# Down projection rewritten: accumulation steps of the conv-out and FFN-down matmuls issued as pairs of 64-row half products in a new bank order

A Trainium2 kernel in Tile, reviewed for correctness before it was run.

## The reference

~~~python
import jax, jax.numpy as jnp
from jax import lax
import numpy as np
D_MODEL = 1024
BATCH = 1
SEQ = 512
DEPTH = 2
N_CONV_LAYERS = DEPTH // 2
N_ATTN_LAYERS = DEPTH - N_CONV_LAYERS
CONV_WIDTH = 3
HEAD_DIM = 64
N_HEADS = D_MODEL // HEAD_DIM
BRANCHES = ((128, 1), (512, 4), (2048, 16))
N_BRANCHES = len(BRANCHES)
Q_WIDTH = N_BRANCHES * N_HEADS * HEAD_DIM
D_FF = -(-8 * D_MODEL // (3 * 256)) * 256
ROPE_THETA = 10000.0
RMS_EPS = 1e-6
NEG_INF = -1e30
kernel_name = "yoco_shortconv_dilated_attention_trunk"
def rms_norm(x, g):
    xf = x.astype(jnp.float32)
    y = xf * lax.rsqrt(jnp.mean(xf * xf, axis=-1, keepdims=True) + RMS_EPS)
    return (y * g.astype(jnp.float32)).astype(x.dtype)
def rope(t, positions):
    half = HEAD_DIM // 2
    inv_freq = ROPE_THETA ** (-jnp.arange(half, dtype=jnp.float32) / half)
    ang = positions.astype(jnp.float32)[..., None] * inv_freq
    cos = jnp.cos(ang)[:, :, None, :]
    sin = jnp.sin(ang)[:, :, None, :]
    t1 = t[..., :half].astype(jnp.float32)
    t2 = t[..., half:].astype(jnp.float32)
    out = jnp.concatenate([t1 * cos - t2 * sin, t2 * cos + t1 * sin], axis=-1)
    return out.astype(t.dtype)
def short_conv_mixer(x, w_in, conv_w, w_out):
    b_gate, c_gate, h = jnp.split(x @ w_in, 3, axis=-1)
    u = c_gate * h
    rhs = conv_w[:, None, :].astype(u.dtype)
    conv = lax.conv_general_dilated(
        u, rhs, window_strides=(1,), padding=[(CONV_WIDTH - 1, 0)],
        dimension_numbers=("NWC", "WIO", "NWC"), feature_group_count=u.shape[-1])
    return (b_gate * conv) @ w_out
def swiglu(x, w_gate_up, w_down):
    g, u = jnp.split(x @ w_gate_up, 2, axis=-1)
    return (jax.nn.silu(g) * u) @ w_down
def dilated_branch(q, k, v, window, dilation):
    band = window // dilation
    B, S, H, Dh = q.shape
    chunk = dilation * band
    Sp = -(-S // chunk) * chunk
    nb = Sp // chunk
    pad = ((0, 0), (0, Sp - S), (0, 0), (0, 0))
    def to_blocks(t):
        t = jnp.pad(t, pad).reshape(B, nb, band, dilation, H, Dh)
        return t.transpose(0, 3, 4, 1, 2, 5)
    def with_prev(t):
        prev = jnp.pad(t, ((0, 0), (0, 0), (0, 0), (1, 0), (0, 0), (0, 0)))[:, :, :, :-1]
        return jnp.concatenate([prev, t], axis=4)
    qb = to_blocks(q * (HEAD_DIM ** -0.5))
    kk = with_prev(to_blocks(k))
    vv = with_prev(to_blocks(v))
    s = jnp.einsum("brhnqd,brhnkd->brhnqk", qb, kk).astype(jnp.float32)
    qi = jnp.arange(band)[:, None]
    kj = jnp.arange(2 * band)[None, :]
    dist = qi + band - kj
    in_band = (dist >= 0) & (dist <= band)
    has_prev = (kj >= band)[None] | (jnp.arange(nb)[:, None, None] > 0)
    mask = in_band[None] & has_prev
    s = jnp.where(mask, s, NEG_INF)
    m = jnp.max(s, axis=-1)
    p = jnp.exp(s - m[..., None])
    l = jnp.sum(p, axis=-1)
    o = jnp.einsum("brhnqk,brhnkd->brhnqd", p, vv.astype(jnp.float32)) / l[..., None]
    lse = m + jnp.log(l)
    o = o.transpose(0, 3, 4, 1, 2, 5).reshape(B, Sp, H, Dh)[:, :S]
    lse = lse.transpose(0, 3, 4, 1, 2).reshape(B, Sp, H)[:, :S]
    return o, lse
def dilated_attention_mixer(x, positions, k_sh, v_sh, w_q, w_o):
    B, S, _ = x.shape
    q = (x @ w_q).reshape(B, S, N_BRANCHES * N_HEADS, HEAD_DIM)
    q = rope(q, positions).reshape(B, S, N_BRANCHES, N_HEADS, HEAD_DIM)
    outs, lses = [], []
    for g, (window, dilation) in enumerate(BRANCHES):
        o, lse = dilated_branch(q[:, :, g], k_sh[:, :, g], v_sh[:, :, g], window, dilation)
        outs.append(o)
        lses.append(lse)
    wts = jax.nn.softmax(jnp.stack(lses, axis=0), axis=0)
    o = jnp.einsum("gbsh,gbshd->bshd", wts, jnp.stack(outs, axis=0))
    return o.astype(x.dtype).reshape(B, S, N_HEADS * HEAD_DIM) @ w_o
def shared_kv(h, positions, kv_norm, w_kv):
    B, S, _ = h.shape
    kv = (rms_norm(h, kv_norm) @ w_kv).reshape(B, S, 2, N_BRANCHES * N_HEADS, HEAD_DIM)
    k = rope(kv[:, :, 0], positions).reshape(B, S, N_BRANCHES, N_HEADS, HEAD_DIM)
    v = kv[:, :, 1].reshape(B, S, N_BRANCHES, N_HEADS, HEAD_DIM)
    return k, v
def setup_inputs(seed: int = 0) -> dict:
    key = jax.random.key(seed)
    ks = jax.random.split(key, 20)
    f32 = jnp.float32
    def w(k, shape, fan_in):
        return jax.random.normal(k, shape, f32) * (fan_in ** -0.5)
    def gain(k, shape):
        return 1.0 + 0.05 * jax.random.normal(k, shape, f32)
    x = jax.random.normal(ks[0], (BATCH, SEQ, D_MODEL), f32)
    offset = jax.random.randint(ks[1], (BATCH, 1), 0, 4096, dtype=jnp.int32)
    positions = offset + jnp.arange(SEQ, dtype=jnp.int32)[None, :]
    nA, nB = N_CONV_LAYERS, N_ATTN_LAYERS
    return {
        "x": x,
        "positions": positions,
        "mix_norm_pre": gain(ks[2], (DEPTH, D_MODEL)),
        "mix_norm_post": gain(ks[3], (DEPTH, D_MODEL)),
        "ffn_norm_pre": gain(ks[4], (DEPTH, D_MODEL)),
        "ffn_norm_post": gain(ks[5], (DEPTH, D_MODEL)),
        "ffn_w_gate_up": w(ks[6], (DEPTH, D_MODEL, 2 * D_FF), D_MODEL),
        "ffn_w_down": w(ks[7], (DEPTH, D_FF, D_MODEL), D_FF),
        "conv_w_in": w(ks[8], (nA, D_MODEL, 3 * D_MODEL), D_MODEL),
        "conv_w": w(ks[9], (nA, CONV_WIDTH, D_MODEL), CONV_WIDTH),
        "conv_w_out": w(ks[10], (nA, D_MODEL, D_MODEL), D_MODEL),
        "kv_norm": gain(ks[11], (D_MODEL,)),
        "w_kv": w(ks[12], (D_MODEL, 2 * Q_WIDTH), D_MODEL),
        "w_q": w(ks[13], (nB, D_MODEL, Q_WIDTH), D_MODEL),
        "w_o": w(ks[14], (nB, N_HEADS * HEAD_DIM, D_MODEL), N_HEADS * HEAD_DIM),
    }
def reference(x, positions, mix_norm_pre, mix_norm_post, ffn_norm_pre, ffn_norm_post,
              ffn_w_gate_up, ffn_w_down, conv_w_in, conv_w, conv_w_out,
              kv_norm, w_kv, w_q, w_o):
    h = x
    for layer in range(DEPTH):
        if layer == N_CONV_LAYERS:
            k_sh, v_sh = shared_kv(h, positions, kv_norm, w_kv)
        hn = rms_norm(h, mix_norm_pre[layer])
        if layer < N_CONV_LAYERS:
            y = short_conv_mixer(hn, conv_w_in[layer], conv_w[layer], conv_w_out[layer])
        else:
            j = layer - N_CONV_LAYERS
            y = dilated_attention_mixer(hn, positions, k_sh, v_sh, w_q[j], w_o[j])
        h = h + rms_norm(y, mix_norm_post[layer])
        f = swiglu(rms_norm(h, ffn_norm_pre[layer]), ffn_w_gate_up[layer], ffn_w_down[layer])
        h = h + rms_norm(f, ffn_norm_post[layer])
    return h
_drawn_inputs = setup_inputs
def setup_inputs(seed=0):
    import zlib
    import numpy as np
    out = dict(_drawn_inputs(seed))
    spreads = {}
    factors = {}
    for name, (base, spread) in spreads.items():
        noise = np.random.default_rng([zlib.crc32(name.encode()), seed]).standard_normal(out[name].shape)
        drawn = base * np.exp(spread * noise) if base else spread * noise
        out[name] = __import__('jax').numpy.asarray(drawn.astype(out[name].dtype))
    for name, factor in factors.items():
        out[name] = (out[name] * factor).astype(out[name].dtype)
    return out
~~~

## The kernel before

This version passed the check below.

~~~python
from contextlib import ExitStack, contextmanager, nullcontext
import concourse.bass as bass
import concourse.tile as tile
from concourse import mybir
from concourse._compat import with_exitstack
F32 = mybir.dt.float32
F32R = mybir.dt.float32r
BF16 = mybir.dt.bfloat16
I32 = mybir.dt.int32
U32 = mybir.dt.uint32
AF = mybir.ActivationFunctionType
ALU = mybir.AluOpType
P = 128
T = 512
NT = T // P
D = 1024
KT = D // P
DFF = 2816
NF = DFF // P
HD = 64
NH = 16
NB = 3
QW = NB * NH * HD
NG = 4
EPS = 1e-6
LINE = 256
MAGIC = 12582912.0
RS = (27.0 / 1024.0) ** (1.0 / 15.0)
PI_IN = 3.1415925
TWO_PI = (6.28125, 0.0019350051879882812, 3.0199159819573507e-07)
@with_exitstack
def trunk(
    ctx: ExitStack,
    tc: tile.TileContext,
    x: bass.AP,
    positions: bass.AP,
    mix_norm_pre: bass.AP,
    mix_norm_post: bass.AP,
    ffn_norm_pre: bass.AP,
    ffn_norm_post: bass.AP,
    ffn_w_gate_up: bass.AP,
    ffn_w_down: bass.AP,
    conv_w_in: bass.AP,
    conv_w: bass.AP,
    conv_w_out: bass.AP,
    kv_norm: bass.AP,
    w_kv: bass.AP,
    w_q: bass.AP,
    w_o: bass.AP,
    consts: bass.AP,
    out: bass.AP,
):
    nc = tc.nc
    PSUM = bass.MemoryType.PSUM
    keep = ctx.enter_context(tc.tile_pool(name="keep", bufs=1))
    wp = ctx.enter_context(tc.tile_pool(name="wp", bufs=2))
    dram = ctx.enter_context(tc.tile_pool(name="dram", bufs=2, space=bass.MemoryType.DRAM))
    psum = ctx.enter_context(tc.tile_pool(name="psum", bufs=4, space=PSUM))
    xp = [keep.tile([P, KT * T], F32R, name=n, align_bytes=LINE) for n in ("xh", "xl")]
    xh, xl = (t.rearrange("p (t k n) -> p t k n", t=NT, n=P) for t in xp)
    zh, zl = (t.rearrange("p (k r j) -> p k r j", k=KT, r=4) for t in xp)
    TJ = P // 4
    h = keep.tile([P, NT, D], F32, name="h")
    ident = keep.tile([P, P], F32, name="ident")
    cst = keep.tile([P, 576], F32, name="cst")
    invf, sgn = cst[:, 0:1], cst[:, 1:2]
    maskA, maskB = cst[:, 2:258], cst[:, 258:514]
    cos = keep.tile([P, T], F32, name="cos")
    sin = keep.tile([P, T], F32, name="sin")
    cols = keep.tile([P, 64], F32, name="cols")
    taps, gq, gkv = cols[:, 0:24], cols[:, 24:32], cols[:, 32:40]
    mhalf = keep.tile([P, 1], F32, name="mhalf")
    nc.vector.memset(mhalf, -0.5)
    def bank(tag, name):
        return psum.tile([P, T], F32, tag=tag, name=name)
    def split(hi, lo, src):
        return [nc.scalar.copy(hi, src).ins,
                nc.vector.tensor_tensor(lo, src, hi.bitcast(F32), ALU.subtract).ins]
    latest = []
    def load(src, a, b):
        raw = wp.tile([P, a, b], F32, tag="raw", name="raw")
        latest[:] = [nc.sync.dma_start(raw, src).ins]
        return raw
    def parts(src, gain=None, pool=wp, bufs=6):
        _, a, b = src.shape
        wh = pool.tile([P, a, b], F32R, tag="wh", name="wh", bufs=bufs, align_bytes=LINE)
        wl = pool.tile([P, a, b], F32R, tag="wl", name="wl", bufs=bufs, align_bytes=LINE)
        if gain is None:
            split(wh, wl, src)
            return wh, wl
        for i in range(a):
            g = gain[:, i:i + 1]
            nc.scalar.mul(wh[:, i], src[:, i], g)
            nc.vector.scalar_tensor_tensor(
                wl[:, i], src[:, i], g, wh[:, i].bitcast(F32), ALU.mult, ALU.subtract)
        return wh, wl
    def gained(raw, gain):
        return [parts(raw[:, k:k + 4], gain[:, k:k + 4]) for k in (0, 4)]
    def load_cols(w, c0):
        return load(w[:, c0:c0 + 256].rearrange("(k p) n -> p k n", p=P), KT, 256)
    traced = []
    def strict(op, *args, **kwargs):
        with tc.issue_after(traced[0]) if traced else nullcontext():
            traced[:] = [op(*args, **kwargs).ins]
    def feature_mm(jobs, t0, t1, attn, fill=None):
        outs = []
        for ps, _ in jobs:
            if attn:
                ps = ps.rearrange("p (r j) -> p r j", r=4)[:, :, t0 * TJ:t1 * TJ]
            else:
                ps = ps[:, t0 * P:t1 * P].rearrange("p (t n) -> p t n", n=P)
            outs.append(ps)
        x = [z[:, :, :, t0 * TJ:t1 * TJ] for z in (zh, zl)] if attn else [
            z[:, t0:t1].rearrange("p t k n -> p k t n") for z in (xh, xl)]
        todo = [(k, p) for k in range(KT) for p in range(3)]
        if t1 - t0 < NT:
            todo.sort(key=lambda kp: kp[1])
        for i, (k, p) in enumerate(todo):
            if fill and i == len(todo) // 2:
                fill()
            for ps, (_, w) in zip(outs, jobs):
                args = ps, w(p == 1, k), x[p == 2][:, k]
                kwargs = {"start": i == 0, "stop": i == len(todo) - 1}
                if fill:
                    strict(nc.tensor.matmul, *args, **kwargs)
                else:
                    nc.tensor.matmul(*args, **kwargs)
    @contextmanager
    def behind(marks):
        with ExitStack() as stack:
            for m in marks:
                stack.enter_context(tc.issue_after(m))
            yield
    def feature_mms(makers, between=None, attn=False, marks=((),) * 4, fill=None):
        half = NT // 2
        if between is None:
            pairs = [m() for m in makers]
            for i in range(0, len(pairs), 2):
                feature_mm(pairs[i:i + 2], 0, NT, attn, fill)
            return [ps for ps, _ in pairs]
        pairs = []
        for i in range(len(makers)):
            if i % 2 == 0:
                for m, mark in zip(makers[i:i + 2], marks[i:i + 2]):
                    with behind(mark):
                        pairs.append(m())
            feature_mm([pairs[i]], 0, half, attn)
            for f in between[i]:
                f()
        for i in range(0, len(pairs), 2):
            feature_mm(pairs[i:i + 2], half, NT, attn)
        return [ps for ps, _ in pairs]
    def makers(tag, raw, gain=None):
        ws = []
        def make(j):
            cs = slice(j * P, (j + 1) * P)
            ps = bank(tag, tag + "f")
            if gain is None:
                w = parts(raw[:, :, cs])
                return ps, lambda low, k: w[low][:, k, :]
            if not ws:
                ws.extend(gained(raw, gain))
            return ps, lambda low, k: ws[k // 4][low][:, k % 4, cs]
        return [lambda j=j: make(j) for j in range(2)]
    def token_mm(outs, ah, al, wh, wl, first, last, strictly=False):
        if strictly:
            for i, o in enumerate(outs):
                strict(nc.tensor.matmul, o, ah, wh[i], start=first, stop=False)
                strict(nc.tensor.matmul, o, ah, wl[i], start=False, stop=False)
                strict(nc.tensor.matmul, o, al, wh[i], start=False, stop=last)
            return
        for i, o in enumerate(outs):
            nc.tensor.matmul(o, ah, wh[i], start=first, stop=False)
        for i, o in enumerate(outs):
            nc.tensor.matmul(o, ah, wl[i], start=False, stop=False)
        for i, o in enumerate(outs):
            mm = nc.tensor.matmul(o, al, wh[i], start=False, stop=last)
        return mm.ins
    HALF = [slice(0, 512), slice(512, 1024)]
    def square(pool, y, ssq, junk=None):
        if junk is not None:
            return nc.vector.tensor_tensor_reduce(
                junk, y, y, 1.0 / 1024.0, 0.0, ALU.mult, ALU.add, ssq).ins
        junk = pool.tile([P, 512], BF16, tag="junk", name="junk")
        return nc.scalar.activation(
            junk, y, AF.Square, scale=1.0 / 32.0, accum_out=ssq).ins
    def rsqrt_mean(pool, ssq, tag):
        a = pool.tile([P, 1], F32, tag=tag + "a", name="a")
        nc.gpsimd.tensor_scalar(a, ssq[:, 0:1], EPS, ssq[:, 1:2], ALU.add, ALU.add)
        y = pool.tile([P, 1], F32, tag=tag + "y", name="y")
        nc.gpsimd.tensor_tensor(y, a, mhalf, ALU.pow)
        return y
    def row_gain(pool, g):
        t = pool.tile([P, D], F32, tag="grow", name="grow")
        with tc.issue_after(latest[0]):
            nc.sync.dma_start(t, g.partition_broadcast(P))
        return t
    def norm_x(pool, tt, gain, junk=(None, None), marks=None):
        ssq = pool.tile([P, 2], F32, tag="ssx", name="ssx")
        for i, c in enumerate(HALF):
            square(pool, h[:, tt, c], ssq[:, i:i + 1], junk[i])
        hn = pool.tile([P, D], F32, tag="hg", name="hn", bufs=3)
        r = rsqrt_mean(pool, ssq, "x")
        for i, c in enumerate(HALF):
            if gain is None:
                mark = nc.vector.tensor_scalar(hn[:, c], h[:, tt, c], r, None, ALU.mult)
            else:
                g = gain[i] if isinstance(gain, list) else gain[:, c]
                mark = nc.vector.scalar_tensor_tensor(
                    hn[:, c], h[:, tt, c], r, g, ALU.mult, ALU.mult)
        if marks is not None:
            marks[:] = [mark.ins]
        return hn
    def to_x(tt, hn, attn=False):
        for i, c in enumerate(HALF):
            ps = bank(("mm", "at")[i], "tr").rearrange("p (k t) -> p k t", t=P)
            for k in range(4):
                nc.tensor.transpose(ps[:, k, :], hn[:, c][:, k * P:(k + 1) * P], ident)
            ks = slice(4 * i, 4 * i + 4)
            if attn:
                js = slice(tt * TJ, tt * TJ + TJ)
                ps = ps.rearrange("p k (j r) -> p k r j", r=4)
                split(zh[:, ks, :, js], zl[:, ks, :, js], ps)
            else:
                marks = split(xh[:, tt, ks, :], xl[:, tt, ks, :], ps)
        return None if attn else marks
    class Next:
        def __init__(self, pool, ys, gpost, gpre, n=0):
            self.pool, self.ys, self.n = pool, ys, n
            self.gpost, self.gpre = (g if g is None else row_gain(pool, g) for g in (gpost, gpre))
            self.hn, self.ssq, self.yg = {}, {}, {}
            self.marks, self.added, self.normed = {}, {}, {}
        def add(self, tt, n):
            y, c = self.ys[tt][n], HALF[n]
            if n == 0:
                self.ssq[tt] = self.pool.tile([P, 2], F32, tag="ssn", name="ssn")
                self.yg[tt] = self.pool.tile([P, D], F32, tag="hg", name="yg", bufs=3)
            yg = self.yg[tt]
            marks = [square(self.pool, y, self.ssq[tt][:, n:n + 1]),
                     nc.vector.tensor_tensor(yg[:, c], y, self.gpost[:, c], ALU.mult).ins]
            if n == 1:
                self.marks[tt] = marks
                r = rsqrt_mean(self.pool, self.ssq[tt], "n")
                for c in HALF:
                    self.added[tt] = nc.vector.scalar_tensor_tensor(
                        h[:, tt, c], yg[:, c], r, h[:, tt, c], ALU.mult, ALU.add).ins
        def norm(self, tt):
            self.hn[tt] = norm_x(self.pool, tt, self.gpre, marks=self.normed.setdefault(tt, []))
        def x(self, tt):
            to_x(tt, self.hn.pop(tt), self.gpre is None)
        def after_half(self, tt, n):
            self.add(tt, n)
            if n == 1:
                self.norm(tt)
            if tt >= 2 and n == self.n:
                self.x(tt - 2)
        def rest(self):
            return {"between": [[], [lambda: self.x(2)], [], [lambda: self.x(3)]],
                    "marks": [self.marks[0]] * 2 + [[self.added[NT - 1]], self.normed[NT - 1]]}
    ahead = []
    def in_turn():
        return tc.issue_after(ahead[0]) if ahead else nullcontext()
    def down(apool, act, w, held_pool, after):
        nk = len(act)
        ys = [[bank("mm", f"y{tt}a"), bank("at", f"y{tt}b")] for tt in range(NT)]
        tail = 6
        held = []
        after = after(ys)
        def step(k, tt, a, w, ns=(0, 1)):
            ts = slice(tt * P, (tt + 1) * P)
            wh, wl = w
            return token_mm(
                [ys[tt][n] for n in ns], a[0][:, ts], a[1][:, ts],
                [wh[:, 0, HALF[n]] for n in ns], [wl[:, 0, HALF[n]] for n in ns],
                k == 0, k == nk - 1)
        for k in range(nk):
            if k % 2 == 0:
                raw = load(w[k * P:(k + 2) * P, :].rearrange("(j p) n -> p j n", p=P), 2, D)
            if k == nk - tail:
                hp = held_pool()
            if nk - tail <= k < nk - 4:
                pool, wk = hp, parts(raw[:, k % 2:k % 2 + 1, :], None, hp, tail - 4)
            else:
                pool, wk = apool, parts(raw[:, k % 2:k % 2 + 1, :])
            bufs = tail - 4 if pool is not apool else 4
            ah = pool.tile([P, T], F32R, tag="ah", name="ah", bufs=bufs, align_bytes=LINE)
            al = pool.tile([P, T], F32R, tag="al", name="al", bufs=bufs, align_bytes=LINE)
            split(ah, al, act[k])
            if k < nk - tail:
                for tt in range(NT):
                    step(k, tt, (ah, al), wk)
            else:
                held.append((k, (ah, al), wk))
        for tt in range(NT):
            for n in range(2):
                with in_turn():
                    for k, a, wk in held:
                        mark = step(k, tt, a, wk, (n,))
                    ahead[:] = [mark]
                with in_turn():
                    after.after_half(tt, n)
        return after
    def ffn(layer, pending, after):
        w = ffn_w_gate_up[layer]
        with ExitStack() as phase:
            apool = phase.enter_context(tc.tile_pool(name=f"a{layer}", bufs=4))
            act = []
            for n, bufs in ((1, NF - 12), (0, 12)):
                actp = tc.tile_pool(name=f"act{layer}{n}", bufs=1)
                stack = phase.enter_context(ExitStack())
                pool = stack.enter_context(actp)
                act = [pool.tile([P, T], F32, tag=f"act{k}", name="act")
                       for k in range(bufs)] + act
            for c in range(NF // 2):
                rg = load_cols(w, c * 256)
                ru = load_cols(w, DFF + c * 256)
                mg, mu = makers("mm", rg), makers("at", ru)
                ps = feature_mms(
                    [mg[0], mu[0], mg[1], mu[1]], **(pending.rest() if c == 0 else {}))
                for j in range(2):
                    s = apool.tile([P, T], F32, tag="silu", name="s", bufs=2)
                    nc.scalar.activation(s, ps[2 * j], AF.Silu)
                    nc.vector.tensor_tensor(act[2 * c + j], ps[2 * j + 1], s, ALU.mult)
            def held_pool():
                stack.close()
                return stack.enter_context(tc.tile_pool(name=f"held{layer}", bufs=2))
            return down(apool, act, ffn_w_down[layer], held_pool, after)
    def norm_pool(stack, n):
        return stack.enter_context(tc.tile_pool(name=f"norm{n}", bufs=2, side="right"))
    norm0 = ctx.enter_context(ExitStack())
    with ExitStack() as phase:
        npool = norm_pool(norm0, 0)
        apool = phase.enter_context(tc.tile_pool(name="ac", bufs=4))
        cp = phase.enter_context(tc.tile_pool(name="conv", bufs=1))
        act = [cp.tile([P, T], F32, name=f"conv{k}") for k in range(KT)]
        stack = phase.enter_context(ExitStack())
        up = stack.enter_context(tc.tile_pool(name="u", bufs=1))
        us = [up.tile([P, T + 2], F32, name=f"u{k}") for k in range(4)]
        angles = [up.tile([P, T], F32, name=f"angle{k}") for k in range(4)]
        w = conv_w_in[0]
        first = []
        g0 = npool.tile([1, D], F32, tag="grow", name="g0")
        ones = up.tile([1, P], F32, name="ones")
        rows = up.tile([40, P], F32, name="rows")
        nc.vector.memset(ones, 1.0)
        nc.scalar.dma_start(g0, mix_norm_pre[0:1, :])
        nc.scalar.dma_start(ident, consts[:, 0:P])
        for tt in range(NT):
            nc.sync.dma_start(h[:, tt, :], x[0, tt * P:(tt + 1) * P, :])
            if tt == 1:
                raw = wp.tile([P, KT, 256], F32, tag="raw", name="raw")
                for j in range(2):
                    cs = slice(j * P, (j + 1) * P)
                    latest[:] = [nc.sync.dma_start(
                        raw[:, :, cs], w[:, D:][:, cs].rearrange("(k p) n -> p k n", p=P)).ins]
                first.append(raw)
        nc.sync.dma_start(rows[0:24, :], conv_w[0].rearrange("j (c p) -> (j c) p", p=P))
        nc.sync.dma_start(rows[24:32, :], mix_norm_pre[1].rearrange("(c p) -> c p", p=P))
        nc.sync.dma_start(rows[32:40, :], kv_norm.rearrange("(c p) -> c p", p=P))
        zeros = up.tile([P, T], BF16, name="zeros")
        junk = up.tile([P, T], BF16, name="junk")
        nc.vector.memset(zeros, 0.0)
        idle = bank("at", "idle")
        def warm(n):
            for _ in range(n):
                mark = nc.tensor.matmul(idle, zeros[:, 0:P], zeros, start=True, stop=True).ins
            return mark
        with tc.issue_after(warm(4)):
            gain0 = [bank("mm", "g0a"), bank("at", "g0b")]
            for g, c in zip(gain0, HALF):
                mark = nc.tensor.matmul(g, ones, g0[:, c], start=True, stop=True).ins
        with tc.issue_after(mark):
            mark = warm(2)
        hn0 = [norm_x(npool, tt, gain0, (None, junk)) for tt in range(2)]
        with tc.issue_after(mark):
            for tt in range(2):
                marks0 = to_x(tt, hn0[tt])
        def x0(tt):
            with behind(marks0):
                hn = norm_x(npool, tt, gain0)
            to_x(tt, hn)
        for c in range(KT // 2):
            rc = first.pop() if first else load_cols(w, D + c * 256)
            rv = load_cols(w, 2 * D + c * 256)
            *pc, pv0, pv1 = feature_mms(
                makers("mm", rc) + makers("at", rv),
                [[], [lambda: x0(2)], [lambda: x0(3)], []] if c == 0 else None,
                marks=[()] + [marks0] * 3)
            pv = pv0, pv1
            if c == 0:
                ps = bank("mm", "colps")
                nc.tensor.transpose(ps[:, 0:40], rows, ident[0:40, 0:40])
                nc.vector.tensor_copy(cols[:, 0:40], ps[:, 0:40])
                for u in us:
                    nc.vector.memset(u[:, 0:2], 0.0)
            rb = load_cols(w, c * 256)
            pb = feature_mms(makers("at", rb))
            for j in range(2):
                k = 2 * c + j
                u = us[k % 4]
                cs = apool.tile([P, T], F32, tag="silu", name="cs", bufs=2)
                nc.scalar.copy(cs, pc[j])
                nc.vector.tensor_tensor(u[:, 2:T + 2], pv[j], cs, ALU.mult)
                acc = act[k]
                nc.vector.tensor_scalar(acc, u[:, 0:T], taps[:, k:k + 1], None, ALU.mult)
                for s in (1, 2):
                    nc.vector.scalar_tensor_tensor(
                        acc, u[:, s:s + T], taps[:, 8 * s + k:8 * s + k + 1], acc,
                        ALU.mult, ALU.add)
                mark = nc.vector.tensor_tensor(acc, pb[j], acc, ALU.mult)
            if c == 0:
                posi = angles[0].bitcast(I32)
                with tc.issue_after(latest[0]):
                    nc.sync.dma_start(cst[:, 0:514], consts[:, P:])
                    nc.sync.dma_start(posi, positions[0].partition_broadcast(P))
                ang, n, r = angles[1:4]
                with tc.issue_after(mark.ins):
                    nc.vector.tensor_copy(
                        n.rearrange("p (r j) -> p r j", r=4),
                        posi.rearrange("p (j r) -> p r j", r=4))
                    nc.vector.tensor_scalar(ang, n, invf, None, ALU.mult)
                    for dst, turn in ((sin, 0.0), (cos, 0.25)):
                        nc.vector.tensor_scalar(
                            n, ang, 0.15915494309189535, turn, ALU.mult, ALU.add)
                        nc.vector.tensor_scalar(n, n, MAGIC, -MAGIC, ALU.add, ALU.add)
                        nc.vector.scalar_tensor_tensor(r, n, -TWO_PI[0], ang, ALU.mult, ALU.add)
                        nc.vector.scalar_tensor_tensor(r, n, -TWO_PI[1], r, ALU.mult, ALU.add)
                        nc.vector.scalar_tensor_tensor(r, n, -TWO_PI[2], r, ALU.mult, ALU.add)
                        if turn:
                            nc.vector.tensor_scalar(r, r, 1.5707963267948966, None, ALU.add)
                        nc.vector.tensor_scalar(r, r, -PI_IN, PI_IN, ALU.max, ALU.min)
                        nc.scalar.activation(dst, r, AF.Sin)
                    nc.vector.tensor_scalar(sin, sin, sgn, None, ALU.mult)
        stack.close()
        pending = down(
            apool, act, conv_w_out[0],
            lambda: phase.enter_context(tc.tile_pool(name="heldc", bufs=2)),
            lambda ys: Next(npool, ys, mix_norm_post[0], ffn_norm_pre[0]))
    pending = ffn(0, pending, lambda ys: Next(npool, ys, ffn_norm_post[0], None))
    ys = [[None, None] for _ in range(NT)]
    ws = []
    def load_wo(n, *where):
        for c in range(2):
            raw = load(w_o[0][c * 512:(c + 1) * 512, HALF[n]].rearrange(
                "(j p) n -> p j n", p=P), 4, 512)
            for j in range(2):
                ws.append(parts(raw[:, 2 * j:2 * j + 2, :], None, *where))
    def wo_step(k, tt, n, strictly=False):
        wh, wl = ws[4 * n + k // 2]
        return token_mm([ys[tt][n]], xh[:, tt, k, :], xl[:, tt, k, :], [wh[:, k % 2, :]],
                        [wl[:, k % 2, :]], k == 0, k == KT - 1, strictly)
    with ExitStack() as inner:
        qkp = inner.enter_context(tc.tile_pool(name="qk", bufs=12))
        tp = inner.enter_context(tc.tile_pool(name="t", bufs=4))
        sp = inner.enter_context(tc.tile_pool(name="s", bufs=1))
        op = inner.enter_context(tc.tile_pool(name="o", bufs=1))
        vp = inner.enter_context(tc.tile_pool(name="v", bufs=1))
        pp = None
        O = op.tile([P, 6, T], F32, name="O")
        def rope(ps, name, g):
            dst = qkp.tile([P, T], F32, tag="qk", name=name)
            sw = tp.tile([P, T], F32, tag="t", name="sw")
            to = "p (b r j) -> p r b j" if g == 0 else "p (r b j) -> p r b j"
            d, w = (z.rearrange(to, r=4, b=NT) for z in (dst, sw))
            y, co, si = (z.rearrange("p (r b j) -> p r b j", r=4, b=NT) for z in (ps, cos, sin))
            for s in range(0, P, 64):
                nc.scalar.copy(w[s:s + 32], y[s + 32:s + 64])
                nc.scalar.copy(w[s + 32:s + 64], y[s:s + 32])
            nc.vector.tensor_tensor(d, y, co, ALU.mult)
            nc.vector.tensor_tensor(w, w, si, ALU.mult)
            nc.vector.tensor_tensor(dst, dst, sw, ALU.add)
            return dst
        def rope_mms(g, i, rest, fill):
            c0 = g * NH * HD + i * 256
            d = []
            ms = []
            for src, gain in ((w_q[0], gq), (w_kv, gkv)):
                tag = "at" if ms and rest else "mm"
                ms += makers(tag, load_cols(src, c0), gain)
                if not rest:
                    d += [rope(ps, f"qk{g}", g) for ps in feature_mms(
                        ms[-2:], None, True, fill=fill)]
                    fill()
            if rest:
                d = [rope(ps, f"qk{g}", g) for ps in feature_mms(ms, attn=True, **rest)]
            return d[0:2], d[2:4]
        def cols0(b):
            return (0, 128) if b == 0 else (256 * b - 128, 256)
        class Heads:
            def __init__(self, i, qk):
                self.i, self.qk = i, qk
                self.pt = [pp.tile([P, 4, (896, 1024)[part]], F32, tag=f"p{part}", name=f"p{part}")
                           for part in range(2)]
                self.st = [sp.tile([P, NT, 4, 2], F32, tag=f"st{part}", name=f"st{part}")
                           for part in range(2)]
                self.vs, self.fs, self.flight, self.o = [], [], [], {}
            def p(self, part, hh, b):
                lo, n = cols0(b) if part == 0 else (256 * b, 256)
                return self.pt[part][:, hh, lo:lo + n]
            def scores(self, part, pr):
                st = self.st[part]
                banks = [[bank("at", "s").rearrange("p (b k) -> p b k", b=2) for _ in range(2)]
                         for _ in range(2)]
                for b in range(NT):
                    for e in range(2):
                        if part == 0 and b + e == 0:
                            continue
                        q, k = self.qk[e + 1 if part else 0]
                        kb = b if part else b - 1 + e
                        for h2 in range(2):
                            rw = slice(64 * h2, 64 * h2 + 64)
                            strict(nc.tensor.matmul,
                                   banks[b // 2][h2][:, b % 2, e * P:(e + 1) * P],
                                   q[pr][rw, b * P:(b + 1) * P], k[pr][rw, kb * P:(kb + 1) * P],
                                   start=True, stop=True)
                for b in range(NT):
                    lo = 128 if part == 0 and b == 0 else 0
                    mask = (maskA, maskB)[part]
                    for h2 in range(2):
                        hh = 2 * pr + h2
                        nc.vector.tensor_tensor_reduce(
                            self.p(part, hh, b), banks[b // 2][h2][:, b % 2, lo:], mask[:, lo:],
                            1.0, -3.0e38, ALU.add, ALU.max, st[:, b, hh, 0:1])
                for hh in (2 * pr, 2 * pr + 1):
                    nm = sp.tile([P, NT], F32, tag="nm", name="nm", bufs=4)
                    nc.vector.tensor_scalar(nm, st[:, :, hh, 0], -0.125, None, ALU.mult)
                    for b in range(NT):
                        p = self.p(part, hh, b)
                        nc.scalar.activation(p, p, AF.Exp, bias=nm[:, b:b + 1], scale=0.125,
                                             accum_out=st[:, b, hh, 1:2])
            def factors(self):
                other = []
                flat = [st.rearrange("p b h x -> p b (h x)") for st in self.st]
                ots = [sp.tile([P, NT, 4, 2], F32, tag=f"ot{n}", name=f"ot{n}") for n in range(2)]
                oflat = [o.rearrange("p b h x -> p b (h x)") for o in ots]
                bounce = [dram.tile([T, 8], F32, tag=f"d{n}", name=f"d{n}") for n in range(2)]
                tiles = [d.rearrange("(r b j) x -> r j b x", r=4, b=NT) for d in bounce]
                rows = [d.rearrange("(r p) x -> p r x", p=P) for d in bounce]
                for r in range(4):
                    nc.gpsimd.dma_start(tiles[0][r], flat[0][r * TJ:(r + 1) * TJ])
                nc.gpsimd.dma_start(rows[1], flat[1])
                for r in range(4):
                    nc.gpsimd.dma_start(oflat[0][r * TJ:(r + 1) * TJ], tiles[1][r])
                nc.gpsimd.dma_start(oflat[1], rows[0])
                for part in range(2):
                    a, b = self.st[part], ots[part]
                    ma, la, mb, lb = a[:, :, :, 0], a[:, :, :, 1], b[:, :, :, 0], b[:, :, :, 1]
                    mx = sp.tile([P, NT, 4], F32, tag="mx", name="mx", bufs=2)
                    ea = sp.tile([P, NT, 4], F32, tag="ea", name="ea", bufs=2)
                    eb = sp.tile([P, NT, 4], F32, tag="eb", name="eb", bufs=2)
                    f = sp.tile([P, NT, 4], F32, tag=f"f{part}", name=f"f{part}", bufs=2)
                    nc.vector.tensor_tensor(mx, ma, mb, ALU.max)
                    nc.vector.tensor_tensor(ea, ma, mx, ALU.subtract)
                    nc.vector.tensor_tensor(eb, mb, mx, ALU.subtract)
                    nc.scalar.activation(ea, ea, AF.Exp, scale=0.125)
                    nc.scalar.activation(eb, eb, AF.Exp, scale=0.125)
                    nc.vector.tensor_tensor(f, ea, la, ALU.mult)
                    nc.vector.tensor_tensor(eb, eb, lb, ALU.mult)
                    nc.vector.tensor_tensor(f, f, eb, ALU.add)
                    nc.vector.reciprocal(f, f)
                    nc.vector.tensor_tensor(f, f, ea, ALU.mult)
                    self.fs.append(f)
            def values(self, g):
                raw = load_cols(w_kv, QW + g * NH * HD + self.i * 256)
                w = gained(raw, gkv)
                v = vp.tile([P, NT, 256], F32, tag=f"v{g}", name=f"v{g}")
                self.vs.append(v)
                ps = [bank("mm", "vps").rearrange("p (b k) -> p b k", b=2) for _ in range(2)]
                def piece(n):
                    for k in range(KT):
                        wh, wl = (x[:, k % 4, :] for x in w[k // 4])
                        for p in range(3):
                            for m in range(2):
                                strict(nc.tensor.matmul,
                                       ps[m][:, n, :], (zh, zh, zl)[p][:, k, 2 * m + n],
                                       (wh, wl, wh)[p],
                                       start=k == 0 and p == 0, stop=k == KT - 1 and p == 2)
                    if n:
                        for m in range(2):
                            rs = slice(2 * m, 2 * m + 2)
                            if g:
                                nc.scalar.copy(v[:, rs, :], ps[m])
                                continue
                            for r in (2 * m, 2 * m + 1):
                                for b in range(NT):
                                    nc.scalar.copy(
                                        v[r * TJ:(r + 1) * TJ, b, :],
                                        ps[m][b * TJ:(b + 1) * TJ, r - 2 * m, :])
                return [lambda: piece(0), lambda: piece(1)]
            def transposed(self, pr, part, hh, b2):
                trf = bank("at", "tr")
                tr = trf.rearrange("p (b k) -> p b k", b=2)
                trs = tp.tile([P, 2, 256], F32, tag="t", name="trs")
                lo0 = 128 if part == 0 and b2 == 0 else 0
                for b in (b2, b2 + 1):
                    lo = 128 if part == 0 and b == 0 else 0
                    p = self.p(part, hh, b)
                    nc.vector.tensor_scalar(
                        p, p, self.fs[part][:, b, hh:hh + 1], None, ALU.mult)
                    for e in range(lo, 256, P):
                        strict(nc.tensor.transpose,
                               tr[:, b - b2, e:e + P], p[:, e - lo:e - lo + P], ident)
                nc.scalar.copy(trs.rearrange("p a b -> p (a b)")[:, lo0:], trf[:, lo0:])
                return trs
            def times_v(self, pr, part, b2, trs):
                new = pr not in self.o
                if new:
                    self.o[pr] = bank("at", "o")
                o = self.o[pr]
                for b in (b2, b2 + 1):
                    for e in range(2):
                        if part == 0 and b + e == 0:
                            continue
                        for hh in range(2):
                            orow = slice(64 * hh, 64 * hh + 64)
                            vcol = slice(128 * pr + 64 * hh, 128 * pr + 64 * hh + 64)
                            v = self.vs[1 + e][:, b, vcol] if part else self.vs[0][:, b - 1 + e, vcol]
                            out = o[orow].rearrange("p (r j) -> p r j", r=4)
                            rhs = trs[hh][:, b - b2, e * P:(e + 1) * P]
                            if part == 0:
                                out = out[:, :, b * TJ:(b + 1) * TJ]
                                rhs = rhs.rearrange("p (r j) -> p r j", r=4)
                            else:
                                out = out[:, b]
                            first = new and b == 0 and e == 0
                            strict(nc.tensor.matmul, out, v, rhs, start=first,
                                   stop=part == 0 and e == 1, skip_group_check=True)
                if part == 1 or b2 == 0:
                    return
                k = 2 * self.i + pr
                if k < 6:
                    nc.scalar.copy(O[:, k, :], o)
                else:
                    heads_x(k, o)
            def units(self):
                def unit(n, what):
                    if n % 2 == 0:
                        self.rest()
                    if what:
                        pr, part, b2 = what
                        self.flight.append((what, [
                            self.transposed(pr, part, hh, b2) for hh in (2 * pr, 2 * pr + 1)]))
                whats = [(pr, part, b2) for pr in range(2) for part in (1, 0) for b2 in (0, 2)]
                return [lambda a=a: unit(*a) for a in enumerate(whats + [None])]
            def rest(self):
                for what, trs in self.flight:
                    self.times_v(*what, trs)
                self.flight.clear()
        def heads_x(k, o):
            split(xh[:, :, k, :].rearrange("p t (j r) -> p t j r", r=4),
                  xl[:, :, k, :].rearrange("p t (j r) -> p t j r", r=4),
                  o.rearrange("p (r t j) -> p t j r", r=4, t=NT))
        todo = []
        def fill():
            if todo:
                todo.pop(0)()
        for i in range(NG):
            qk = [rope_mms(g, i, pending.rest() if i == 0 and g == 0 else {}, fill)
                  for g in range(NB)]
            while todo:
                fill()
            if pp is None:
                norm0.close()
                pp = inner.enter_context(tc.tile_pool(name="p", bufs=1))
            heads = Heads(i, qk)
            todo += [lambda a=(part, pr): heads.scores(*a)
                     for part in range(2) for pr in range(2)]
            for g in range(NB):
                for piece in heads.values(g):
                    fill()
                    piece()
            heads.factors()
            todo += [lambda: None] * (3 if i < NG - 1 else 0) + heads.units()
        load_wo(0)
        for k in range(6):
            heads_x(k, O[:, k, :])
        for tt in range(NT):
            ys[tt][0] = bank("mm", f"y{tt}")
        steps = [(k, tt) for k in range(6) for tt in range(NT)]
        for n, f in enumerate(list(todo)):
            for s in steps[3 * n:3 * n + 3]:
                wo_step(*s, 0, True)
            f()
    with ExitStack() as phase:
        npool = norm_pool(phase, 1)
        wo = phase.enter_context(ExitStack())
        wop = wo.enter_context(tc.tile_pool(name="wo", bufs=4))
        pending = Next(npool, ys, mix_norm_post[1], ffn_norm_pre[1], 1)
        load_wo(1, wop, 4)
        for tt in range(NT):
            ys[tt][1] = bank("at", f"y{tt}")
        tail = 7, 0
        for n in range(2):
            for k in range((6, 0)[n], tail[n]):
                for tt in range(NT):
                    wo_step(k, tt, n)
        for tt in range(NT):
            for n in range(2):
                with in_turn():
                    for k in range(tail[n], KT):
                        mark = wo_step(k, tt, n)
                    ahead[:] = [mark]
                with in_turn():
                    pending.after_half(tt, n)
        wo.close()
        class Last(Next):
            def after_half(self, tt, n):
                self.add(tt, n)
                if n == 1:
                    for q, c in zip((nc.sync, nc.scalar if tt == NT - 1 else nc.sync), HALF):
                        q.dma_start(out[0, tt * P:(tt + 1) * P, c], h[:, tt, c])
        ffn(1, pending, lambda ys: Last(npool, ys, ffn_norm_post[1], None))
_INS = ["x", "positions", "mix_norm_pre", "mix_norm_post", "ffn_norm_pre", "ffn_norm_post",
        "ffn_w_gate_up", "ffn_w_down", "conv_w_in", "conv_w", "conv_w_out", "kv_norm",
        "w_kv", "w_q", "w_o"]
def _consts():
    import numpy as np
    neg = np.float32(-1e30)
    p = np.arange(P)
    c = np.zeros((P, 130 + 512), np.float32)
    c[:, 0:128] = np.eye(P, dtype=np.float32)
    half = HD // 2
    c[:, 128] = (10000.0 ** (-(np.arange(half, dtype=np.float32)) / np.float32(half))).astype(np.float32)[p % half]
    c[:, 129] = np.where(p % HD < half, -1.0, 1.0)
    q, k = p[:, None], p[None, :]
    tq, tk = (4 * (z % 32) + z // 32 for z in (q, k))
    c[:, 130:258] = np.where(tk >= tq, 0, neg)
    c[:, 258:386] = np.where(tk <= tq, 0, neg)
    c[:, 386:514] = np.where(k <= q, 0, neg)
    c[:, 514:642] = np.where((k <= q) & (k % 4 == q % 4), 0, neg)
    return c
def kernel(**inputs):
    import numpy as np
    import concourse.bacc as bacc
    from concourse.bass_utils import run_bass_kernel_spmd
    nc = bacc.Bacc("TRN2", target_bir_lowering=False, num_devices=1)
    arrays, args = {}, []
    given = {n: np.ascontiguousarray(inputs[n]) for n in _INS}
    given["consts"] = _consts()
    for name, a in given.items():
        arrays[f"in_{name}"] = a
        args.append(nc.dram_tensor(f"in_{name}", a.shape, mybir.dt.from_np(a.dtype), kind="ExternalInput").ap())
    args.append(nc.dram_tensor("out_0", (1, T, D), F32, kind="ExternalOutput").ap())
    with tile.TileContext(nc, schedule_with_timeline_sim=True) as tc:
        trunk(tc, *args)
    r = run_bass_kernel_spmd(nc, [arrays], core_ids=[0])
    return r.results[0]["out_0"]
~~~

## The change

The down projections spend most of their TensorE time on full 128-row fp32r matmuls issued one after another. The change cuts each of these products, outside the last six held k-tiles, into two contractions over 64 partitions, so that the upper and lower row tiles of the array can work side by side. The two halves are issued alternately, with the second half running two banks ahead of the first, so that the two row tiles do not write one PSUM bank together. A `touched` set puts `start` on whichever half reaches a bank first, and the held tail still closes each group with `stop`.

~~~diff
--- before.py
+++ after.py
@@ -259,9 +259,9 @@
                     "marks": [self.marks[0]] * 2 + [[self.added[NT - 1]], self.normed[NT - 1]]}
     ahead = []
     def in_turn():
         return tc.issue_after(ahead[0]) if ahead else nullcontext()
-    def down(apool, act, w, held_pool, after):
+    def down(apool, act, w, held_pool, after, by_rows):
         nk = len(act)
         ys = [[bank("mm", f"y{tt}a"), bank("at", f"y{tt}b")] for tt in range(NT)]
         tail = 6
         held = []
@@ -272,8 +272,26 @@
             return token_mm(
                 [ys[tt][n] for n in ns], a[0][:, ts], a[1][:, ts],
                 [wh[:, 0, HALF[n]] for n in ns], [wl[:, 0, HALF[n]] for n in ns],
                 k == 0, k == nk - 1)
+        touched = set()
+        def product(what, part, first):
+            a, w, tt, n = what
+            o = ys[tt][n]
+            s = slice(64 * part, 64 * part + 64)
+            if by_rows:
+                nc.tensor.matmul(o, a[s], w[s], start=(tt, n) not in touched, stop=False)
+                touched.add((tt, n))
+            else:
+                nc.tensor.matmul(o[s], a[:, s], w, start=first, stop=False)
+        def steps(k, a, w):
+            for t0 in (0, 2):
+                todo = [(a[i][:, tt * P:(tt + 1) * P], w[j][:, 0, HALF[n]], tt, n)
+                        for i, j in ((0, 0), (0, 1), (1, 0)) for tt in (t0, t0 + 1)
+                        for n in range(2)]
+                for i, what in enumerate(todo):
+                    product(what, 0, k == 0 and i < 4)
+                    product(todo[(i + 2) % 12] if by_rows else what, 1, k == 0 and i < 4)
         for k in range(nk):
             if k % 2 == 0:
                 raw = load(w[k * P:(k + 2) * P, :].rearrange("(j p) n -> p j n", p=P), 2, D)
             if k == nk - tail:
@@ -286,10 +304,9 @@
             ah = pool.tile([P, T], F32R, tag="ah", name="ah", bufs=bufs, align_bytes=LINE)
             al = pool.tile([P, T], F32R, tag="al", name="al", bufs=bufs, align_bytes=LINE)
             split(ah, al, act[k])
             if k < nk - tail:
-                for tt in range(NT):
-                    step(k, tt, (ah, al), wk)
+                steps(k, (ah, al), wk)
             else:
                 held.append((k, (ah, al), wk))
         for tt in range(NT):
             for n in range(2):
@@ -323,9 +340,9 @@
                     nc.vector.tensor_tensor(act[2 * c + j], ps[2 * j + 1], s, ALU.mult)
             def held_pool():
                 stack.close()
                 return stack.enter_context(tc.tile_pool(name=f"held{layer}", bufs=2))
-            return down(apool, act, ffn_w_down[layer], held_pool, after)
+            return down(apool, act, ffn_w_down[layer], held_pool, after, True)
     def norm_pool(stack, n):
         return stack.enter_context(tc.tile_pool(name=f"norm{n}", bufs=2, side="right"))
     norm0 = ctx.enter_context(ExitStack())
     with ExitStack() as phase:
@@ -434,9 +451,9 @@
         stack.close()
         pending = down(
             apool, act, conv_w_out[0],
             lambda: phase.enter_context(tc.tile_pool(name="heldc", bufs=2)),
-            lambda ys: Next(npool, ys, mix_norm_post[0], ffn_norm_pre[0]))
+            lambda ys: Next(npool, ys, mix_norm_post[0], ffn_norm_pre[0]), True)
     pending = ffn(0, pending, lambda ys: Next(npool, ys, ffn_norm_post[0], None))
     ys = [[None, None] for _ in range(NT)]
     ws = []
     def load_wo(n, *where):
~~~

## The check

The check is the build for the chip, then a run in the instruction-level simulator with its race detector on. The run must end, and the outputs must be finite and agree with the reference within bounds. The ways it can end:

A. it passes
B. a data race: two accesses to the same memory (SBUF, PSUM or DRAM) that nothing orders, a PSUM bank conflict among them
C. a semaphore race: a wait that different increments can meet, or an increment or clear that is not ordered with a wait and can change what the wait sees
D. deadlock or hang: instructions wait on each other for ever, whether the build finds the cycle, the simulator stops, or the run times out
E. NaN or inf turns up in an output or on the way
F. wrong values: finite, but they differ from the reference by more than the check allows
G. a read of memory that was never written or still holds another tile's data, or an access out of bounds
H. the build refuses the kernel: no space, an operand or instruction that the hardware rules do not allow, or a check of the builder such as low-precision accumulation
I. the chip stops the program with an error

## The review, before the run

**Row tiles meeting in a PSUM bank.** This is the main risk. The Trainium skill's PSUM page says different row tiles may not write the same bank at the same time and that software must keep them apart.

`todo` has 12 entries per `t0`, and entry i goes to bank i mod 4 of that pair of token tiles. Part 0 walks banks 0,1,2,3,… while part 1, through `todo[(i + 2) % 12]`, walks 2,3,0,1,…. The issue order is b0/p0, b2/p1, b1/p0, b3/p1, b2/p0, b0/p1 and so on.

Part 1 writes b2 at i=0 and part 0 writes b2 at i=2, with another product on each row tile in between. Since 12 is a multiple of 4, the wrap keeps the offset: i=10 pairs b2 with b0, and i=11 pairs b3 with b1. The next `t0` uses four other banks. The first held step spans all 128 rows, so it cannot run beside either half.

Nothing like `strict` pins this order, so Tile may move a matmul whose `wl` or `al` is late. If `wl` lags, b3/p1, b2/p0, b3/p0 become neighbours; b3/p0 still queues behind b2/p0 on its own row tile. Same-bank writes stay in program order as WAW dependencies on one engine.

**Start flags.** `start=(tt, n) not in touched` is evaluated in trace order. For `t0` = 0 the first writers are (0,0) part 0, (1,0) part 1, (0,1) part 0 and (1,1) part 1. Each writes the whole [128, 512] bank, so it clears and sets every written-bit. The later half adds. `touched` is local to one `down` call, so the FFN calls do not inherit it.

**Stop flags.** `stop=False` throughout `steps`. The held loop ends with k = nk−1, and `token_mm` closes on `al`·`wh` with `stop=last`. Held k is at least 2, so the old `k == 0` start never fires again. Groups in different banks were already interleaved, and each group keeps one output region, so the group check sees nothing new.

**Coverage.** Each of the 12 entries appears once with part 0 and once with part 1, since (i+2) mod 12 is a permutation. Rows 0–63 and 64–127 of `a` and `w` are cut by the same `s`, so the sum equals the old product. The three terms `ah`·`wh`, `ah`·`wl` and `al`·`wh` are all present. Conv runs `steps` for k = 0, 1, and the FFN for k = 0..15. Only fp32 addition order changes.

**Legality.** The slices are [64, 128] and [64, 512], both starting at partition 0 or 64, which are legal row-tile starts. `scores` already runs 64-row matmuls at both starts, though in F32 rather than F32R. The skill notes that float32r forces the full column group. The output here is all 128 columns from partition 0, so that does not bite. The branch writing `o[s]` would meet it, but both calls pass `True`, so it is never traced. Both slices keep dtype F32R.

**Slots and deadlock.** First writes per tag are y0a, y1a, y2a, y3a for `mm` and y0b..y3b for `at`, the same order as before. Eight banks are used, four per tag. `ah`/`al` (bufs 4), `wh`/`wl` (bufs 6), `raw` (bufs 2) and the held pool are allocated in the same order as before. Outside the held k-tiles, all readers of k's `ah`, `al`, `wh` and `wl` still precede the next k in program order. No `issue_after` edge is added.

**Cross-engine hazards.** ACT and DVE read `ys` only in `after_half`, after the closing matmul of that bank, and Tile supplies that dependency as before. No manual semaphore is touched.

**Uninitialised reads.** Every bank is fully written by its start matmul before any accumulation.

**Least trusted place.** It is `product` under `by_rows`: F32R on a 64-row tile, and two row tiles sharing a bank with order kept only by emission order and same-engine dependencies. A stricter checker could refuse either one, but no rule shown here is broken by the traced order.

Chances: A 72, B 10, C 1, D 4, E 1, F 4, G 1, H 6, I 1.

Forecast: A.

## The result

The version failed with a data race.

~~~text
PsumBankConflict: PSUM bank conflict (core 0): PE WRITE(y1a_1136) and the earlier PE WRITE(y1a_1136) both use PSUM bank 7, partitions 0-31, and nothing orders them: the earlier instruction is PE instruction #721 and engine PE is only synchronized with PE instructions through #671. PSUM collision: two Tensor Engine matmuls from different row tiles (stationary operands at SBUF partitions 64 and 0, tiling mode 64x128) write the same PSUM bank quadrant (partitions 0-127 and 0-127) without ordering. The PE array runs different row tiles of one tiling mode concurrently; on trn2 this is NRT error 1004 (PSUM_COLLISION) at 4 or more fp32 columns per matmul and silently wrong sums at 1-2 columns. Order the two with a semaphore wait, or put them on different banks. (neuron-cc's scheduler fences such pairs, in a pass concourse does not run; Tile serializes the accesses to each PSUM bank.)
Prior Instruction I-1157 :  PE Matmult out=[dt.float32@y1a_1136_set:[[512, 128], [1, 512]]] in=[dt.float32r@wh_1148_set+65536:[[1024, 64], [1, 512]], dt.float32r@ah_1152_set+32896:[[512, 64], [1, 128]]] start_tensor_calc=True stop_tensor_calc=False tile_size=(64, 128) tile_position=(64, 0) 
Current Instruction I-1160 :  PE Matmult out=[dt.float32@y1a_1136_set:[[512, 128], [1, 512]]] in=[dt.float32r@wh_1148_set:[[1024, 64], [1, 512]], dt.float32r@ah_1152_set+128:[[512, 64], [1, 128]]] start_tensor_calc=False stop_tensor_calc=False tile_size=(64, 128) tile_position=(0, 0) 
~~~

## Why

**The fault.** Under `by_rows` the two halves of one product go to one bank from different row tiles. `s = slice(64 * part, 64 * part + 64)` gives part 0 the operands at partitions 0–63 and part 1 those at 64–127. `nc.tensor.matmul(o, a[s], w[s], ...)` sends both to the same `o = ys[tt][n]`. No wait stands between them.

**Matching the message.** The row lengths are 512 for `ah` and 1024 for `wh`. The prior instruction reads `wh` at 65536 = 64·1024, so n = 0. It reads `ah` at 32896 = 64·512 + 128, so tt = 1. This is part 1 of bank `y1a`. The current instruction reads `wh` at 0 and `ah` at 128, which is part 0 of the same product and bank.

Entry 2 of `todo` for `t0` = 0 is (hi, hi, tt 1, n 0). Part 1 of it is issued at i = 0 through `todo[(i + 2) % 12]`, and part 0 at i = 2. The order is b0/p0, b2/p1, b1/p0, b3/p1, b2/p0. The second and fifth are three apart, as I-1157 and I-1160 are.

`start_tensor_calc=True` on I-1157 marks the first touch of that bank, so k = 0. The call is the conv one. Before it the code issues 672 feature matmuls, 8 for warm-up and gain, 32 transposes in `to_x` and 1 for the columns. That is 713, just short of #721, and the FFN's down comes far later.

**Why nothing orders them.** The rotation by two puts two other products between the pair, but none of them waits for I-1157. The tool's last known synchronisation of PE with itself is #671. It does not accept issue order as ordering between row tiles, because the array runs the row tiles of one tiling mode concurrently. The clause that Tile serializes accesses to each bank did not yield a wait here.

The same pattern recurs in each bank over every k of `steps` and in the FFN calls. The tool stopped at the first pair.

**What has nothing to do with it.** The `touched` flags behave as written: start is True on I-1157 and False on I-1160. The tile slots, held tail and coverage of terms play no part in the message.

**Repair (none shown; not run).** The smallest one the evidence supports is to put back, in place of `steps(k, (ah, al), wk)`,

`for tt in range(NT):`
`step(k, tt, (ah, al), wk)`

Those are the 128-row matmuls of the version that passed. This removes the row tiles, so it cures the fault, but it gives up the speed sought.

Passing `False` instead of `True` in both `down` calls would split output columns, with `nc.tensor.matmul(o[s], a[:, s], w, ...)`. The halves then write disjoint partitions of the bank. `times_v` already does this with F32 operands and `o[orow]`. Whether F32R is accepted in that form is not shown.

**Not settled.** A larger rotation would still be spacing without a wait; no run tests it. Separate banks per row tile would need 16, and all eight are in use.

## On a chip

The Trainium skill's PSUM page says row tiles of one mode writing one bank × quadrant at the same time raise error 1004 at four or more fp32 columns, and that software must synchronise them; these matmuls have 512 columns. The same skill's TensorE page says matmuls start and end in program order, and with two products in between the pair may in fact never overlap. Nothing shown measures that spacing on a chip, so real harm is possible but not established.

## The review in hindsight

The review put the right hazard first and named `product` under `by_rows` as least trusted, then closed it wrongly and left B at 10. The step that failed is taking as an order "Part 1 writes b2 at i=0 and part 0 writes b2 at i=2, with another product on each row tile in between", backed by "Same-bank writes stay in program order as WAW dependencies on one engine".

It took spacing in the instruction stream for ordering. Program order on TensorE gives no completion wait between two row tiles, and concurrent row tiles are the very purpose of the change. The review had stated the rule that software must keep them apart, then asked for no wait that does so.

The code held a contrast. In `scores`, `rw = slice(64 * h2, 64 * h2 + 64)` picks the row tile, and `banks[b // 2][h2]` picks a bank with the same `h2`, so each row tile has its own bank. The review used `scores` as a precedent for 64-row slices without noticing that difference. Asking what makes the second write of `y1a` wait for the first to complete would have found only issue order on one engine.

Its checks of start flags and coverage agree with the message as far as it reaches.

## What to carry to other kernels

When a contraction is split over row tiles of the TensorE array, list the writers of each PSUM bank by row tile. Two row tiles of one mode that accumulate into one bank × quadrant need a real wait or an explicit drain between them, or separate banks; products issued in between did not count as an order here. Same-engine program order, and the framework's own bank tracking, should not be taken as that wait. Splitting the output columns at a multiple of 32 puts the halves on disjoint quadrants of a bank, which the PSUM page allows for column tiles; the start flags then have to be checked quadrant by quadrant.
